# A change to a kernel

A Trainium2 kernel in Tile. Each change is traced through the code before it is run; then its result is given, and at the end why.

## The inputs

From the reference program:

~~~python
D_MODEL = 1024
BATCH = 1
SEQ = 2048
DEPTH = 2
N_MIXERS = 2
N_GLA = (DEPTH + 1) // N_MIXERS
N_RWKV = DEPTH // N_MIXERS
GLA_HEADS = 4
GLA_KEY_WIDTH = D_MODEL // 2
GLA_VAL_WIDTH = D_MODEL
GLA_DK = GLA_KEY_WIDTH // GLA_HEADS
GLA_DV = GLA_VAL_WIDTH // GLA_HEADS
GLA_GATE_RANK = 16
GLA_GATE_NORMALIZER = 16.0
GLA_CHUNK = 64
GLA_IN = 2 * GLA_KEY_WIDTH + 2 * GLA_VAL_WIDTH + GLA_GATE_RANK
RWKV_HEAD = 64
RWKV_WIDTH = D_MODEL
RWKV_HEADS = RWKV_WIDTH // RWKV_HEAD
RWKV_DECAY_RANK = 64
RWKV_ICLR_RANK = 64
RWKV_IN = 4 * RWKV_WIDTH + RWKV_DECAY_RANK + RWKV_ICLR_RANK
RMS_EPS = 1e-6
GN_EPS = 64e-5
kernel_name = "hybrid_gla_rwkv7_interleaved"
_first_inputs = setup_inputs
_narrow_inputs = setup_inputs
~~~

The reference program's inputs, by name, type and shape:

~~~text
x: float32 [1, 2048, 1024]
gla_pre_norm: float32 [1, 1024]
gla_w_in: float32 [1, 1024, 3088]
gla_w_alpha_up: float32 [1, 16, 512]
gla_b_alpha: float32 [1, 512]
gla_head_norm: float32 [1, 256]
gla_w_out: float32 [1, 1024, 1024]
gla_post_norm: float32 [1, 1024]
rwkv_pre_norm: float32 [1, 1024]
rwkv_w_in: float32 [1, 1024, 4224]
rwkv_mu: float32 [1, 4224]
rwkv_w0: float32 [1, 1024]
rwkv_w_decay_up: float32 [1, 64, 1024]
rwkv_a0: float32 [1, 1024]
rwkv_w_iclr_up: float32 [1, 64, 1024]
rwkv_k_k: float32 [1, 1024]
rwkv_k_a: float32 [1, 1024]
rwkv_r_k: float32 [1, 16, 64]
rwkv_ln_w: float32 [1, 1024]
rwkv_ln_b: float32 [1, 1024]
rwkv_w_out: float32 [1, 1024, 1024]
rwkv_post_norm: float32 [1, 1024]
~~~

## The kernel

This version passes the check below. Parts that the changes do not touch are left out, as marked.

~~~python
import heapq
import math
from contextlib import ExitStack
from types import SimpleNamespace
import concourse.bass as bass
import concourse.tile as tile
from concourse import mybir
from concourse._compat import with_exitstack
F32 = mybir.dt.float32
F32R = mybir.dt.float32r
AF = mybir.ActivationFunctionType
ALU = mybir.AluOpType
PSUM = bass.MemoryType.PSUM
DRAM = bass.MemoryType.DRAM
P = 128
T = 2048
# ... lines 17 to 19 left out
NH = T // HALF
TB = 512
NTB = HALF // TB
C = 64
NC_ = TB // C
GH, GDK, GDV = 4, 128, 256
SC = 128
NS = TB // SC
# ... lines 28 to 32 left out
        "gla_post_norm", "rwkv_pre_norm", "rwkv_w_in", "rwkv_mu", "rwkv_w0", "rwkv_w_decay_up", "rwkv_a0",
        "rwkv_w_iclr_up", "rwkv_k_k", "rwkv_k_a", "rwkv_r_k", "rwkv_ln_w", "rwkv_ln_b", "rwkv_w_out",
        "rwkv_post_norm"]
_OUTS = [((1, T, D), "float32")]
def _places(*groups):
    res = {}
    for name, p in groups:
        res.update((f"{name}{j}", q) for j, q in enumerate(p)) if isinstance(p, tuple) else res.update({name: p})
    return res
class Trunk:
    def __init__(self, ctx, tc, ins, out):
        self.tc, self.nc, self.i, self.out = tc, tc.nc, ins, out
        self.sb = ctx.enter_context(tc.tile_pool(name="sb", bufs=1))
        self.pp = ctx.enter_context(tc.tile_pool(name="pp", bufs=1, space=PSUM))
        self.dr = ctx.enter_context(tc.tile_pool(name="dr", bufs=1, space=DRAM))
        self.n = 0
        self.last = {}
        self.clock, self.events = None, []
# ... lines 51 to 57 stand in the diff
        return self.sb.tile([P, *shape], dt, tag=tag, name=f"{tag}_{self.n}", bufs=self.BUFS[tag])
    def const(self, name, shape, dt=F32):
        return self.sb.tile(shape, dt, tag=name, name=name, bufs=1)
    def ps(self, tag, shape):
        self.n += 1
        return self.pp.tile(shape, F32, tag=tag, name=f"ps_{tag}_{self.n}", bufs=self.PB[tag])
    def put(self, name, fn, base=None):
        if self.clock is None:
            fn()
            return
        self.n += 1
        t = (self.clock if base is None else base) + self.PLACE[name]
        heapq.heappush(self.events, (t, self.n, fn))
    def run(self, until):
        while self.events and self.events[0][0] < until:
            self.clock, _, fn = heapq.heappop(self.events)
            fn()
        self.clock = until
    def mm(self, out, lhsT, rhs, start=True, stop=True):
        return self.nc.tensor.matmul(out, lhsT, rhs, start=start, stop=stop)
    def order(self, key, ins):
        prev = self.last.get(key)
        if prev is not None:
            self.tc.add_manual_dep(ins.ins, prev.ins.name,
                                   mybir.DependencyInfo(mybir.DependencyClass.NoSync, mybir.DependencyReason.DATA),
                                   reason="accumulation groups of one bank")
        self.last[key] = ins
    def mm3(self, out, lh, ll, rh, rl, nk, lsel, rsel, key=None, first=True, last=True):
        n = 3 * nk
        j = 0
        for k in range(nk):
            for a, b in ((lh, rh), (lh, rl), (ll, rh)):
                ins = self.mm(out, lsel(a, k), rsel(b, k), start=first and j == 0, stop=last and j == n - 1)
                if key is not None:
                    self.order(key, ins)
                j += 1
    def blocksum(self, out, hi, lo):
        self.mm(out, self.bo, hi, stop=False)
        self.mm(out, self.bo, lo, start=False)
    def split(self, src, hi, lo, quick=False):
        g = self.nc.gpsimd
        if not quick:
            g.tensor_scalar(hi, src, 1.0, 0.0, op0=ALU.mult, op1=ALU.add)
# ... lines 101 to 103 left out
        for c in (slice(0, n), slice(n, 2 * n)):
            self.nc.scalar.copy(hi[:, c], src[:, c])
            self.nc.vector.tensor_sub(lo[:, c], src[:, c], hi[:, c].bitcast(F32))
    def wfetch(self, src, a, b, quick=False, more=None, tags=("wh", "wl", None)):
# ... lines 108 to 111 left out
        st = self.t(tags[2] or ("ws", "Ti")[self.raws % 2], 1024)[:, :w]
        V = lambda t: t.rearrange("p (k c) -> p k c", k=a)
        nc.sync.dma_start(V(st)[:, :, 0:b], src.rearrange("(k p) c -> p k c", p=P))
        if more is not None:
            nc.sync.dma_start(V(st)[:, :, b:], more.rearrange("(k p) c -> p k c", p=P))
        def split():
            hi, lo = (self.t(t, 1024, dt=F32R)[:, :w] for t in tags[:2])
            if quick is not None:
                self.split(st, hi, lo, quick)
                return V(hi), V(lo)
            def part(c):
                c = slice(c * w // 3, (c + 1) * w // 3)
                nc.scalar.copy(hi[:, c], st[:, c])
                nc.gpsimd.tensor_sub(lo[:, c], st[:, c], hi[:, c].bitcast(F32))
            return V(hi), V(lo), [lambda c=c: part(c) for c in range(3)]
        return split
    def eighths(self, src, done, then):
# ... lines 129 to 131 left out
        def load(k):
            st = self.t("qs", TB)
            self.nc.sync.dma_start(st, src[k * P:(k + 1) * P, :])
            def high():
                self.nc.scalar.copy(hi[:, k, :], st)
                self.put("part.low", low)
            def low():
                self.nc.vector.tensor_sub(lo[:, k, :], st, hi[:, k, :].bitcast(F32))
                then()
            self.put("part.high", high)
        return [lambda k=k: load(k) for k in range(NK)]
    def setup(self, ahead=True):
        nc, i = self.nc, self.i
        g = nc.gpsimd
        if ahead:
            staged = [self.t("A", D) for _ in range(4)]
            gb = [self.t("bv", TB) for _ in range(2)]
# ... lines 149 to 153 left out
        ident = self.ident = self.const("ident", [P, P])
        g.memset(ident, 0.0)
        g.affine_select(out=ident, in_=ident, compare_op=ALU.not_equal, fill=1.0, base=0, pattern=[[-1, P]],
                        channel_multiplier=1)
        cc = self.cc = self.const("cc", [P, 6])
        for j, v in enumerate((1.0, 15 * math.log(2.0), GN_EPS, -0.5)):
            g.memset(cc[:, j:j + 1], v)
        self.one, self.c15, self.geps, self.nhalf = (cc[:, j:j + 1] for j in range(4))
# ... lines 162 to 165 left out
        self.ys = [[self.dr.tile([D, TB], F32, tag=f"ys_{l}_{q}", name=f"ys_{l}_{q}", bufs=1)
                    for q in range(NH * NTB)] for l in range(2)]
    def constants(self):
        nc, g, ident = self.nc, self.nc.gpsimd, self.ident
        mk = self.mask = self.const("mask", [P, P])
# ... lines 171 to 188 left out
        for h in (0, 64):
            g.tensor_scalar(cen[h:h + 64, h:h + 64], ident[h:h + 64, h:h + 64], 1.0, -1.0 / 64, op0=ALU.mult,
                            op1=ALU.add)
# ... lines 192 to 194 left out
        X = mybir.AxisListType.X
        nc.vector.tensor_reduce(m4q, ident.rearrange("p (q r c) -> p q r c", q=4, r=4), axis=X, op=ALU.add)
        nc.vector.tensor_reduce(m4, m4q.rearrange("p q r -> p r q"), axis=X, op=ALU.add)
        nc.vector.tensor_reduce(id32, ident.rearrange("p (q j) -> p j q", q=4), axis=X, op=ALU.add)
        m2 = self.m2 = self.const("m2", [P, 2])
        nc.vector.tensor_reduce(m2, m4.rearrange("p (u h) -> p u h", u=2), axis=X, op=ALU.add)
        mask16 = self.mask16 = self.const("mask16", [P, 32])
        g.memset(mask16[:, 16:32], 0.0)
        nc.vector.tensor_reduce(mask16[:, 0:1], id32[:, 16:32], axis=X, op=ALU.add)
        nc.vector.tensor_copy(mask16[:, 1:16], mask16[:, 0:1].broadcast_to([P, 15]))
# ... lines 205 to 207 left out
        self.Q = [self.t(t, GDV) for t in ("Tl", "TD", "TT", "wt")]
# ... lines 209 to 212 left out
    def params(self):
        nc, i = self.nc, self.i
        rows = self.t("L", 1024)
        vecs = [("mu", i["rwkv_mu"], 33), ("w0", i["rwkv_w0"], 8), ("a0", i["rwkv_a0"], 8), ("kk", i["rwkv_k_k"], 8),
                ("ka", i["rwkv_k_a"], 8), ("rk", i["rwkv_r_k"], 8), ("lw", i["rwkv_ln_w"], 8),
                ("lb", i["rwkv_ln_b"], 8), ("ba", i["gla_b_alpha"], 4), ("gh", i["gla_head_norm"], 2)]
        tot = sum(v[2] for v in vecs)
# ... lines 220 to 226 left out
        tp = self.ps("tp", [P, 512])
        nc.tensor.transpose(tp[:, 0:tot], rows[0:tot, 0:P], self.ident[0:tot, 0:tot])
        prm = self.const("prm", [P, tot])
        nc.vector.tensor_copy(prm, tp[:, 0:tot])
# ... lines 231 to 234 left out
        for dst, src, bias in (("omu", "mu", 1.0), ("nw0", "w0", 0.0), ("na0", "a0", 0.0), ("oka", "ka", 1.0)):
            nc.vector.tensor_scalar(self.v[dst], self.v[src], -1.0, bias, op0=ALU.mult, op1=ALU.add)
    def yrows(self, layer, half, j):
        q, c = divmod(8 * half + j, 4)
        return self.ys[layer][q][:, c * P:(c + 1) * P]
    def rstd(self, ss, n):
        nc = self.nc
        w = ss.shape[1]
        u = self.t("s1", 8)
        nc.vector.tensor_scalar(u[:, 0:w], ss, 1.0 / n, RMS_EPS, op0=ALU.mult, op1=ALU.add)
        r = self.t("s1", 8)
        nc.gpsimd.tensor_tensor(r[:, 0:w], u[:, 0:w], self.nhalf.broadcast_to([P, w]), op=ALU.pow)
        return r[:, 0:w]
    def norms(self, src, gb, done, staged=None):
# ... lines 249 to 253 left out
        if staged is None:
            pair = [self.t("A", D) for _ in range(2)]
        def square(j):
# ... lines 257 to 261 left out
            ss = self.t("s1", 8)
            ins = nc.scalar.activation(lo[:, :, j * P:(j + 1) * P], xt.rearrange("p (k c) -> p k c", k=NK), AF.Square,
                                       accum_out=ss[:, 0:1])
            if staged is None:
                self.order("start", ins)
            xts[j], rs[j] = xt, self.rstd(ss[:, 0:1], D)
        def scale(j):
            for kg in range(2):
                c2 = slice(kg * TB, (kg + 1) * TB)
                nc.vector.scalar_tensor_tensor(xts[j][:, c2], xts[j][:, c2], rs[j], gb[kg], op0=ALU.mult, op1=ALU.mult)
        def turn(j, kg):
            cols = slice(j * P, (j + 1) * P)
            tp = self.ps("tp", [P, 4, P])
            for k in range(4):
                nc.tensor.transpose(tp[:, k, :], xts[j][:, (kg * 4 + k) * P:(kg * 4 + k + 1) * P], self.ident)
            o = hi[:, kg * 4:kg * 4 + 4, cols]
            res = nc.scalar.copy(o, tp)
            nc.vector.tensor_sub(lo[:, kg * 4:kg * 4 + 4, cols], tp, o.bitcast(F32))
            return res
        return square, scale, turn
    def prenorm(self, src, gb, done):
        square, scale, turn = self.norms(src, gb, done)
        square(0)
        scale(0)
        for j in range(4):
            if j < 3:
                square(j + 1)
                scale(j + 1)
            for kg in range(2):
                yield self.PRE[0] + self.PRE[1] * (2 * j + kg)
                turn(j, kg)
    def acc(self, py, y, W):
        for k in range(NK):
            if k % 2 == 0:
                yield
            for m, (a, b) in enumerate(((0, 0), (0, 1), (1, 0))):
                self.mm(py, y[a][:, k, :], W[b][:, k, :], start=k == 0 and m == 0, stop=k == NK - 1 and m == 2)
    def outfirst(self, j, y, W):
        py = self.ps("pj", [P, TB])
        yield from self.acc(py, y, W)
        o = self.t(("kx", "rx")[j % 2], TB)
        self.nc.scalar.copy(o, py)
        self.nc.sync.dma_start(self.raw[j * P:(j + 1) * P, :], o)
    def outproj(self, take, W, g, res, dst, raw=None, g2=None, h2=None):
# ... lines 306 to 311 left out
        for ch, t in enumerate(gb2):
            nc.sync.dma_start(t, g2[0, c2(ch)].partition_broadcast(P))
        def finish(half, j, py, ss):
# ... lines 315 to 332 left out
            for ch in range(2):
                nc.vector.scalar_tensor_tensor(hs[ch], xt[ch], r, gb2[ch], op0=ALU.mult, op1=ALU.mult)
                tp = self.ps("ch", [P, 4, P])
# ... lines 336 to 344 left out
        for grp in groups:
            py = {}
# ... lines 347 to 362 left out
    def layer1out(self, x):
# ... lines 364 to 366 left out
        for ch in range(2):
            rh = self.t("R", NK, TB, dt=F32R)
            rl = self.t("R", NK, TB, dt=F32R)
            for k in range(NK):
                st = self.t(("kx", "rx")[k % 2], TB)
# ... lines 372 to 389 left out
        for _ in proj:
# ... lines 391 to 402 left out
        a(o, o, AF.Exp, scale=-1.0)
# ... lines 404 to 455 left out
    def load_alpha(self, h):
        us = self.t("us", 2, P)
        for r in (0, 16, 32):
            self.nc.sync.dma_start(us[r:r + 16, 0, :], self.i["gla_w_alpha_up"][0, :, h * P:(h + 1) * P])
        up = self.uh[0:48, 0, :]
# ... lines 461 to 463 left out
    def start(self, proj, norms, load, fetched, loaded):
        square, scale, turn = norms
# ... lines 466 to 514 left out
    def gla_proj(self, u, half, h, nxt, tbs, hT, take, ads, res):
# ... lines 516 to 528 left out
        def face(tb):
            tp = self.ps("tp", [P, NS, SC])
# ... lines 531 to 536 left out
            pz = self.ps("tp", [P, TB])
# ... lines 538 to 572 left out
        for tb, o in zip(tbs, res):
            v = o[2] = self.t("A", NS, GDV)
            pv = [self.ps(t, [P, w]) for t in ("ch", "ch", "pj", "pj")]
# ... lines 576 to 597 left out
        for which in self.feats(h, (2, 3, 4, 5)):
            W = take()
            for tb, o in zip(tbs, res):
# ... lines 601 to 607 left out
                else:
                    if u % 2 == 0:
                        if b == 0:
                            sg = self.t("ra", 2, TB)
# ... lines 612 to 617 left out
    def gla_rec(self, half, h, tb, span, q, k, v, sg, f):
        nc = self.nc
        at = lambda p: span[0] + span[1] * p
        Q = self.Q[h]
        yield at(self.REC[0])
        pt = self.ps("tp", [P, NS, SC])
# ... lines 624 to 635 left out
        pa = self.ps("tp", [P, NS, SC])
# ... lines 637 to 645 left out
        def pair(tag, x):
            t = self.t(tag, 2, GDV, dt=F32R)
            nc.scalar.copy(t[:, 0], x)
            (nc.vector if tag == "wa" else nc.gpsimd).tensor_sub(t[:, 1], x, t[:, 0].bitcast(F32))
            return t[:, 0], t[:, 1]
        def three(out, a, b, start, stop, key=None):
            for j, (x, y) in enumerate(((0, 0), (0, 1), (1, 0))):
                ins = self.mm(out, a[x], b[y], start=start and j == 0, stop=stop and j == 2)
                if key is not None:
                    self.order(key, ins)
        Qb = self.t("BK", 2, GDV)
        Qf = self.t("y", 2, GDV)
        Qn = Qb[:, 1, :]
        nc.gpsimd.tensor_scalar(Qn, Q, f[:, 4:5], 0.0, op0=ALU.mult, op1=ALU.add)
        og = [self.t("BK", 2, GDV) for _ in range(2)]
        ss = self.t("s1", 8)
        po = None
        Qhl, vhl = pair("wa", Qn), pair("qs", v[:, 0, :])
        for n in range(NS):
            yield at(self.REC[2] + self.REC[3] * n)
            if n % 2 == 0:
                po = self.ps(("y", "x")[n // 2], [P, 2, GDV])
            key = po.tensor.name
            pS = self.ps("tp", [P, GDV])
            three(pS, (kh[:, n, :], kl[:, n, :]), vhl, True, True)
            ab = [((atth[:, n, :], attl[:, n, :]), vhl), ((qh[:, n, :], ql[:, n, :]), Qhl)]
            for j, (a, b) in enumerate(reversed(ab) if n == 0 else ab):
                three(po[:, n % 2, :], a, b, j == 0, j == 1, key)
            if n < NS - 1:
                vhl = pair(("S", "qs")[n % 2], v[:, n + 1, :])
            nc.gpsimd.tensor_scalar(Qf[:, n % 2, :], Qn, f[:, n:n + 1], 0.0, op0=ALU.mult, op1=ALU.add)
            Qn = Q if n == NS - 1 else Qb[:, n % 2, :]
            nc.vector.scalar_tensor_tensor(Qn, pS, f[:, n:n + 1], Qf[:, n % 2, :], op0=ALU.mult, op1=ALU.add)
# ... lines 679 to 687 left out
        for b in range(2):
            yield at(self.REC[4] + self.REC[5] * b)
            pt = self.ps("tp", [P, NS, SC])
            for n in range(NS):
                nc.tensor.transpose(pt[:, n, :], og[n // 2][:, n % 2, b * P:(b + 1) * P], self.ident)
            oT = self.t(("sq", "BK")[b], TB)
            nc.vector.scalar_tensor_tensor(oT, pt.rearrange("p a b -> p (a b)"), self.v["gh"][:, b:b + 1], sg[b],
# ... lines 695 to 697 left out
    def shifted(self, name, pp, blk, o, then):
# ... lines 699 to 701 left out
        def last():
            nc.vector.scalar_tensor_tensor(o, pp, self.v["omu"][:, blk:blk + 1], ts[:, 0:TB], op0=ALU.mult, op1=ALU.add)
            if then is not None:
                then()
            self.put(name + ".carry", lambda: nc.gpsimd.tensor_scalar(cr, ts[:, TB:TB + 1], 1.0, 0.0, op0=ALU.mult,
                                                                      op1=ALU.add))
        def previous():
            nc.scalar.activation(ts[:, 1:TB + 1], pp, AF.Copy, scale=self.v["mu"][:, blk:blk + 1])
            self.put(name + ".sum", last)
        nc.gpsimd.tensor_scalar(ts[:, 0:1], cr, 1.0, 0.0, op0=ALU.mult, op1=ALU.add)
        self.put(name + ".mu", previous)
    def projw(self, name, hT, W, blk, o, then=None):
        pp = self.ps("pj", [P, TB])
        for k in range(NK):
            if k % 2 == 0:
                yield
            for m, (a, b) in enumerate(((0, 0), (0, 1), (1, 0))):
                self.mm(pp, W[a][:, k, :], hT[b][:, k, :], start=k == 0 and m == 0, stop=k == NK - 1 and m == 2)
        self.shifted(name, pp, blk, o, then)
    def lowrank(self, o, res):
        nc = self.nc
        H = (slice(0, 64), slice(64, 128))
        z = o[0:64, :]
        def tanh1():
            nc.scalar.activation(z, z, AF.Exp, scale=-2.0)
            self.put("tanh2", tanh2)
        def tanh2():
            nc.vector.tensor_scalar(z, z, 1.0, None, op0=ALU.add)
# ... lines 730 to 733 left out
        def tanh4():
            nc.vector.tensor_scalar(z, z, 2.0, -1.0, op0=ALU.mult, op1=ALU.add)
            self.put("high", high)
        def high():
            res.extend(self.t(t, TB, dt=F32R) for t in ("xw", "xa"))
            for h, x in zip(H, res):
                nc.scalar.copy(x[h], o[h])
            self.put("low", low)
        def low():
            for h, x in zip(H, res):
                nc.vector.tensor_sub(o[h], o[h], x[h].bitcast(F32))
            self.put("swap", swap)
        def swap():
            ps = self.ps("tp", [P, TB])
            for h in range(2):
                self.mm(ps[H[1 - h]], self.ident[H[h], H[h]], o[H[h]])
            self.put("face", lambda: face(ps))
        def face(ps):
            nc.scalar.copy(res[0][H[1]], ps[H[1]])
            nc.vector.tensor_copy(res[1][H[0]], ps[H[0]])
        self.put("tanh1", tanh1)
    def load_up(self, hp):
        i = self.i
        us = self.up = self.t("us", 2, P)
        for b, w in enumerate((i["rwkv_w_decay_up"], i["rwkv_w_iclr_up"])):
            for h in (0, 64):
                self.nc.sync.dma_start(us[h:h + 64, b, :], w[0, :, hp * P:(hp + 1) * P])
    def split_up(self, j):
        g, us = self.nc.gpsimd, self.up
        if j == 0:
            g.tensor_scalar(self.uh, us, 1.0, 0.0, op0=ALU.mult, op1=ALU.add)
            return
        for b in range(2):
            q = slice(64 * b, 64 * b + 64)
# ... lines 768 to 770 left out
    EARLY = 2
    SPAN = (0.6, 1, 1)
    END = (12, 12, 12, 12)
    def rwkv(self, g, out):
        nc, i = self.nc, self.i
        w, wo = i["rwkv_w_in"][0], i["rwkv_w_out"][0]
        off = dict(kx=8, rx=0, vx=16, sg=24, wa=32)
        steps = [(half, hp, tb) for half in range(NH) for tb in range(NTB) for hp in range(NHP)]
        N = len(steps)
        hT, W, tiles, parts = [], [], {}, []
        keys, blocks = [], []
        for n in range(-1, N + 1):
            m = n + 1
            if m < N:
                keys += [("wa", m)] * (m % NHP == 0) + [("kx", m), ("rx", m), ("vx", m)]
            if n >= N - 1:
                keys += [("out", j) for j in ((0, 1), (2, 3))[n - N + 1]]
            sg = n if n < self.EARLY else n - 1
            keys += [("sg", sg)] * (n >= 0 and (n == 0 or sg >= self.EARLY or n < self.EARLY))
# ... lines 790 to 798 left out
        def fetch():
            nxt.raw = None
            if blocks:
                src, a, b, quick = (*blocks.pop(0), False)[:4]
                st = self.t("ws", 1024)
                nc.sync.dma_start(st.rearrange("p (k c) -> p k c", k=a), src.rearrange("(k p) c -> p k c", p=P))
                nxt.raw = st, quick
        def split(name):
            if nxt.raw is None:
                return
            st, quick = nxt.raw
            pair = []
            ready.append(pair)
            def high():
                hi, lo = (self.t(t, 1024, dt=F32R) for t in ("wh", "wl"))
                pair.extend(x.rearrange("p (k c) -> p k c", k=NK) for x in (hi, lo))
                if quick:
                    self.split(st, hi, lo, True)
                    fetch()
                else:
                    nc.gpsimd.tensor_scalar(hi, st, 1.0, 0.0, op0=ALU.mult, op1=ALU.add)
                    self.put(name + ".low", lambda: low(hi, lo))
            def low(hi, lo):
                nc.gpsimd.tensor_sub(lo, st, hi.bitcast(F32))
                fetch()
            if quick:
                high()
            else:
                self.put(name + ".high", high)
        def more():
            if parts and len(blocks) < 25:
                self.put("part", parts.pop(0))
        def take(name="out"):
            split(name)
            if parts and len(blocks) >= 25 and len(blocks) % self.EVERY == 0:
                self.put("part", parts.pop(0))
            return ready.pop(0)
        def stream():
            for name, m in keys:
# ... lines 838 to 840 left out
                half, hp, tb = steps[m]
                blk = off[name] + (hp if name != "wa" else 0)
# ... lines 843 to 848 left out
                if name == "sg" and (m == 0 or hp == NHP - 1):
# ... lines 850 to 852 left out
                    else:
                        ch = q - NH * NTB
                        parts.extend(self.eighths(wo[:, ch * TB:(ch + 1) * TB], W, more))
# ... lines 856 to 859 left out
        for m, t in enumerate(self.first):
            k = slice(2 * m, 2 * m + 2)
            nc.scalar.copy(hi[:, k, :], t)
            (nc.gpsimd if m == 3 else nc.vector).tensor_sub(lo[:, k, :], t, hi[:, k, :].bitcast(F32))
        self.S = self.t("S", NHP, C)
        nc.gpsimd.memset(self.S, 0.0)
        self.ul = self.t("ul", 2, P, dt=F32R)
        for b in range(2):
            q = slice(64 - 64 * b, 128 - 64 * b)
            nc.gpsimd.tensor_scalar(self.ul[q, b, :], self.ident[q, :], 0.0, 0.0, op0=ALU.mult, op1=ALU.add)
        self.Ti = self.t("Ti", NC_, 2 * C)
        nc.gpsimd.memset(self.Ti, 0.0)
# ... lines 872 to 878 left out
        for _ in range(4 * 4 + 1):
            next(filler)
        self.clock = 0.0
        with self.tc.manual_schedule(engines={mybir.EngineType.PE, mybir.EngineType.DVE, mybir.EngineType.Activation,
                                              mybir.EngineType.Pool}):
            for n in range(N + 3):
                cnt = (12 if n == self.EARLY else 16) + self.MORE[n % NHP] * (n < N - NHP) if n + 1 < N else self.END[n + 1 - N]
                names = [f"f{c}" for c in range(16) if cnt > 12 or c % 4 != 3] + [f"e{c}" for c in range(cnt - 16)]
                for f in names:
                    self.put(f, lambda: next(filler, None), n)
                if n < N:
                    half, hp, tb = steps[n]
                    nx = steps[n + 1][1] if n + 1 < N else None, steps[n + 2][1] if n + 2 < N else None
                    self.step(n, half, hp, tb, tiles["x", n - hp], nx, tiles)
                self.run(n + 1)
            self.run(N + 9)
        self.clock = None
# ... lines 896 to 911 stand in the diff
        ("inv_t", 1.4268), ("inv_tt", 1.5042), ("inv_tt2", 1.7010), ("k_mul", 0.3125), ("k_rate", 0.2612),
# ... lines 913 to 938 stand in the diff
    PRE = 0.2, 0.1
    def merge(self, *gens):
        act = [[next(g, None), j, g] for j, g in enumerate(gens)]
        while True:
            act = [a for a in act if a[0] is not None]
            if not act:
                return
            a = min(act, key=lambda a: (int(a[0] * self.SLOTS + 1e-6), a[1]))
            a[0] = next(a[2], None)
    def step(self, n, half, hp, tb, wa, nx, tiles):
        nc = self.nc
        act, dve, pool = nc.scalar, nc.vector, nc.gpsimd
        col = lambda name: self.v[name][:, hp:hp + 1]
        V3 = lambda a: a.rearrange("p (c t) -> p c t", c=NC_)
        f1 = lambda a: a.rearrange("p c t -> p (c t)")
        H = (slice(0, 64), slice(64, 128))
        hf = [slice(j * NC_ // 2, (j + 1) * NC_ // 2) for j in range(2)]
        put = lambda name, fn: self.put(name, fn, n)
        T = SimpleNamespace()
        def piece(fn):
            put(fn.__name__, fn)
        def pieces(count):
            return lambda fn: [put(f"{fn.__name__}{j}", lambda j=j: fn(j)) for j in range(count)]
        @piece
        def zero():
            T.s = self.t("s", NC_, C + 1)
            pool.memset(T.s[:, :, 0:1], 0.0)
            T.s1 = T.s[:, :, 1:C + 1]
        @piece
        def pw():
            T.pw = self.ps("tp", [P, TB])
            for u in (self.uh, self.ul):
                self.mm(T.pw, u[:, 0, :], wa[0], start=u is self.uh, stop=u is self.ul)
        @piece
        def s_exp():
            act.activation(T.s1, V3(T.pw), AF.Exp, scale=-1.0, bias=col("nw0"))
        @piece
        def s_ln():
            act.activation(T.s1, T.s1, AF.Ln, bias=self.one)
        @piece
        def s_inv():
            act.activation(T.s1, T.s1, AF.Exp, scale=-1.0)
        @piece
        def scan():
            T.ep = self.t("ce", NC_, C + 1)
            dve.tensor_tensor_scan(f1(T.ep), self.m520, f1(T.s), 0.0, op0=ALU.mult, op1=ALU.add)
        @piece
        def e_minus():
            T.em = V3(f1(T.s)[:, 0:TB])
            act.activation(T.em, T.ep[:, :, 1:C + 1], AF.Exp, scale=KAPPA)
        @piece
        def e_plus():
            act.activation(f1(T.ep), f1(T.ep), AF.Exp, scale=-KAPPA)
        @piece
        def ends():
            T.pc = self.t("cs", 8)
            pool.tensor_scalar(T.pc, T.ep[:, :, C], 1.0, 0.0, op0=ALU.mult, op1=ALU.add)
        @piece
        def pa():
            T.pa = self.ps("tp", [P, TB])
            for u in (self.uh, self.ul):
                self.mm(T.pa, u[:, 1, :], wa[1], start=u is self.uh, stop=u is self.ul)
# ... lines 1001 to 1006 left out
        def a_exp():
            T.a = self.t("a", TB)
            act.activation(T.a, T.pa, AF.Exp, scale=-1.0, bias=col("na0"))
        @piece
        def a_ln():
            act.activation(T.a, T.a, AF.Ln, bias=self.one)
        @piece
        def a_inv():
            act.activation(T.a, T.a, AF.Exp, scale=-1.0)
        @pieces(2)
        def ae(j):
            if j == 0:
                T.ae = [self.t(t, NC_ // 2, C) for t in ("TD", "TT")]
            pool.tensor_tensor(T.ae[j], V3(T.a)[:, hf[j]], T.em[:, hf[j]], op=ALU.mult)
        @piece
        def k_rate():
            pool.tensor_scalar(T.a, T.a, col("ka"), col("oka"), op0=ALU.mult, op1=ALU.add)
# ... lines 1024 to 1028 left out
        def kk():
            T.kk = self.t("kkx", TB)
            pool.tensor_scalar(T.kk, tiles["kx", n], col("kk"), 0.0, op0=ALU.mult, op1=ALU.add)
# ... lines 1032 to 1043 left out
        def pn():
            T.pn = self.ps("tp", [P, TB])
            self.blocksum(T.pn, T.hl[:, 0, :], T.hl[:, 1, :])
        @piece
        def n_ln():
            act.activation(T.sq, T.pn, AF.Ln, scale=2.0 ** 30)
        @piece
        def n_exp():
            act.activation(T.sq, T.sq, AF.Exp, scale=-0.5, bias=self.c15)
# ... lines 1053 to 1056 left out
        def bk_k():
            T.bk = self.t("bk", NC_, 3 * C)
            dve.tensor_mul(T.bk[:, :, C:2 * C], V3(T.k), T.em)
        @piece
        def ra_a():
            T.ra = self.t("ra", NC_, 2 * C)
            dve.tensor_mul(T.ra[:, :, 0:C], V3(T.kk), T.ep[:, :, 0:C])
        @pieces(2)
        def bk_b(j):
            dve.scalar_tensor_tensor(T.bk[:, hf[j], 0:C], V3(T.kk)[:, hf[j]], -1.0, T.ae[j], op0=ALU.mult, op1=ALU.mult)
        @piece
        def bk_copy():
            act.copy(T.bk[64:128, :, 2 * C:], T.bk[64:128, :, 0:C])
            T.lh = T.bk[H[0], :, 0:2 * C], T.bk[H[1], :, C:3 * C]
        @piece
        def ra_r():
            T.r = tiles["rx", n]
            pool.tensor_tensor(T.ra[:, :, C:], V3(T.r), T.ep[:, :, 1:C + 1], op=ALU.mult)
        @pieces(2)
        def pv(j):
            if j == 0:
                T.pv = self.ps("tp", [P, NC_ // 2, 2, C])
                T.v = tiles["vx", n]
            for j in (2 * j, 2 * j + 1):
                self.mm(T.pv[:, j], T.v[:, 2 * j * C:2 * (j + 1) * C], self.cen)
        @pieces(2)
        def ve(cg):
            if cg == 0:
                T.ve = [self.t("ve", 4, 2, C) for _ in range(2)]
            v = T.ve[cg]
            for e in range(2):
                for h in range(2):
                    act.copy(v[H[1 - h], e::2, h, :], T.pv[H[e], 2 * cg:2 * cg + 2, h, :])
# ... lines 1090 to 1092 left out
        @piece
        def r_high():
            T.rh = self.t("kkx", TB, dt=F32R)
            act.copy(T.rh, T.r)
        @piece
        def r_low():
            T.rl = self.t("s", TB, dt=F32R)
            dve.tensor_sub(T.rl, T.r, T.rh.bitcast(F32))
        @piece
        def pb():
            T.pb = self.ps("tp", [P, TB])
            self.blocksum(T.pb, T.rh, T.rl)
        @piece
        def bonus():
            T.bv = self.t("bv", TB)
            dve.tensor_mul(T.bv, T.pb, T.v)
        @pieces(4)
# ... lines 1110 to 1116 stand in the diff
                T.pA[cg] = [self.ps("tp", [P, 4, 2 * C]) for _ in range(2)]
            for c in (2 * j, 2 * j + 1):
                for h in range(2):
                    self.mm(T.pA[cg][h][:, c % 4, :], T.lh[h][:, c, :], T.ra[H[h], c, :])
# ... lines 1121 to 1127 stand in the diff
            if j == 0:
                T.AD = self.t("AD", 16, 2, NC_)
# ... lines 1130 to 1136 stand in the diff
                T.pB = [self.ps("tp", [P, NC_, C]) for _ in range(2)]
            for c in range(4 * j, 4 * j + 4):
                for h in range(2):
                    nc.tensor.transpose(T.pB[h][:, c, :], T.lh[h][:, c, :], self.ident[H[h], H[h]])
        @pieces(2)
        def tokens(h):
            if h == 0:
                T.BK = [self.t("BK", 4, 2, C) for _ in range(2)]
            for cg in range(2):
                act.copy(T.BK[cg][:, :, h, :], T.pB[h][:, cg * 4:cg * 4 + 4, :])
        @piece
        def lanes():
            L = self.t("L", 1024)
            T.L = L[:, 0:512].rearrange("p (t s) -> p t s", t=16)
            T.M = L[:, 512:768].rearrange("p (t s) -> p t s", t=16)
            T.E = L[:, 768:1024].rearrange("p (i m) -> p i m", i=32)
            dve.transpose(T.L, T.AD.rearrange("p t u c -> p (t u) c").unsqueeze(2).broadcast_to([P, 32, 2, NC_]))
        @pieces(2)
        def pick(u):
            if u == 0:
                dve.tensor_scalar(T.M, T.L[:, :, 0:16], self.m2[:, 0:1], None, op0=ALU.mult)
            else:
                dve.scalar_tensor_tensor(T.M, T.L[:, :, 16:32], self.m2[:, 1:2], T.M, op0=ALU.mult, op1=ALU.add)
        @pieces(28)
        def elim(j):
            s = 1 + j // 2
            m = 15 - s
            if j % 2 == 0:
                T.u = self.t("pp", 72)[:, 0:m * s].rearrange("p (t j) -> p t j", t=m)
                dve.tensor_mul(T.u, T.M[:, s + 1:16, s:s + 1].broadcast_to([P, m, s]),
                               T.M[:, s:s + 1, 0:s].broadcast_to([P, m, s]))
# ... lines 1168 to 1170 left out
        def unit_diag():
            pool.memset(T.M.rearrange("p t s -> p (t s)")[:, 0:256:17], 1.0)
        @pieces(4)
        def spread(j):
            half, u = divmod(j, 2)
            o, x, k = T.E[:, 16 * u:16 * u + 16, :], T.M[:, :, 8 * half:8 * half + 8], self.m4[:, 2 * u + half:2 * u + half + 1]
            if half == 0:
                dve.tensor_scalar(o, x, k, None, op0=ALU.mult)
            else:
                dve.scalar_tensor_tensor(o, x, k, o, op0=ALU.mult, op1=ALU.add)
        @piece
        def inv_t():
            T.TD = self.t("TD", NC_, 32)
            dve.transpose(T.TD.rearrange("p c (r m) -> p m r c", r=4), T.E.rearrange("p i m -> p m i"))
        @piece
        def inv_tt():
            T.TT = self.t("TT", NC_, 32)
            dve.transpose(f1(T.TT), f1(T.TD))
        @piece
        def pL():
            T.pL = self.ps("x", [P, NC_, 32])
            for c in range(NC_):
# ... lines 1193 to 1199 stand in the diff
            dve.tensor_mul(T.W, T.pL, self.mask16.unsqueeze(1).broadcast_to([P, NC_, 32]))
        @piece
        def pM():
            T.pM = self.ps("x", [P, NC_, 32])
            for c in range(NC_):
                for q in range(4):
                    q = slice(32 * q, 32 * q + 32)
                    self.mm(T.pM[q, c, :], T.TT[q, c, :], T.W[q, c, :])
        @piece
        def inv_add():
            dve.tensor_add(T.TD, T.pM, T.TD)
        @piece
        def inv_tt2():
            dve.transpose(f1(T.TT), f1(T.TD))
        @piece
        def pW():
            T.pW = self.ps("x", [P, NC_, 32])
# ... lines 1217 to 1223 stand in the diff
                T.wt = self.t("wt", NC_, 32)
            a1 = slice(64 * h + 32, 64 * h + 64)
            act.copy(T.wt[a1], T.pW[a1])
        @pieces(4)
        def Ti(q):
            b = slice(32 * q, 32 * q + 32)
            if q < 2:
                act.copy(self.Ti[b, :, b], T.TD[b])
            else:
                pool.tensor_scalar(self.Ti[b, :, b], T.TD[b], 1.0, 0.0, op0=ALU.mult, op1=ALU.add)
        @piece
        def pT():
            T.pT = self.ps("x", [P, NC_, 32])
            for c in range(NC_):
                for h in range(2):
                    a1 = slice(64 * h + 32, 64 * h + 64)
                    self.mm(T.pT[a1, c, :], T.TT[a1, c, :], T.wt[a1, c, :])
        @pieces(2)
        def Tl(h):
# ... lines 1243 to 1253 stand in the diff
                T.X0 = self.t("sq", 4, 2 * C)
            if j == 2:
# ... lines 1256 to 1262 stand in the diff
            if cg:
                T.pX1 = pX
            else:
                T.pX0 = pX
# ... lines 1267 to 1324 stand in the diff
            act.activation(T.y2, T.y, AF.Square)
        @piece
        def y_high():
            T.yh = self.t("sq", TB, dt=F32R)
            act.activation(T.yh, T.y, AF.Square)
        @piece
        def y_low():
            T.yl = self.t("a", TB, dt=F32R)
            dve.tensor_sub(T.yl, T.y2, T.yh.bitcast(F32))
        @piece
        def pg():
            T.pg = self.ps("ch", [P, TB])
            self.blocksum(T.pg, T.yh, T.yl)
        @piece
        def g_ln():
            act.activation(T.y2, T.pg, AF.Ln, scale=1.0 / C, bias=self.geps)
        @piece
        def g_exp():
            act.activation(T.y2, T.y2, AF.Exp, scale=-0.5)
        @piece
        def y_norm():
            pool.tensor_tensor(T.y, T.y, T.y2, op=ALU.mult)
        @piece
        def y_bonus():
            dve.scalar_tensor_tensor(T.y, T.y, col("lw"), T.bv, op0=ALU.mult, op1=ALU.add)
        @piece
        def sg_exp():
            T.g = tiles["sg", n]
            act.activation(T.y2, T.g, AF.Exp, scale=-1.0)
        @piece
        def sg_ln():
            act.activation(T.y2, T.y2, AF.Ln, bias=self.one)
        @piece
        def sg_inv():
            act.activation(T.y2, T.y2, AF.Exp, scale=-1.0)
        @piece
        def sg_mul():
            pool.tensor_tensor(T.g, T.g, T.y2, op=ALU.mult)
        @piece
        def y_gate():
            dve.scalar_tensor_tensor(T.g, T.y, col("lb"), T.g, op0=ALU.add, op1=ALU.mult)
            nc.sync.dma_start(self.ys[1][NTB * half + tb][hp * P:(hp + 1) * P, :], T.g)
# ... lines 1367 to 1391 left out
~~~

## The check

Each version is built for the chip and then run in the instruction-level simulator with its race detector on. The run must end, and the outputs must be finite and agree with the reference within bounds. A version can fail by a data race, a semaphore race, a deadlock, NaN or inf, wrong values, a read of memory that it has not written, or a refusal by the build. The simulator fills memory that was never written with NaN and refuses most reads of bytes that still belong to an earlier tile. Tile gives a tile its slot at its first write; tiles of one tag take their slots in the order in which the code first writes them, while other ready work may be reordered; a deadlock over slots is found when the kernel is built.

## Change 1, to the kernel above

~~~diff
--- before.py
+++ after.py
@@ -51,7 +51,7 @@
         self.raws = 0
     BUFS = dict(R=4, S=1, ul=1, ws=1, Ti=1, wh=2, wl=2, qs=1, A=5, ra=3, ve=5, BK=4, bk=1, kx=2, rx=2, vx=2, sg=2, bv=3, ts=1, s=1, ce=1,
                 a=1, kkx=1, sq=1, y=1, AD=1, L=1, Tl=1, TD=1, TT=1, pp=1, wt=1, wa=1, xw=1, xa=1, us=1,
-                st=4, cs=4, s1=8)
+                cs=4, s1=8)
     PB = dict(pj=2, tp=2, x=1, ch=2, y=1)
     def t(self, tag, *shape, dt=F32):
         self.n += 1
@@ -896,16 +896,15 @@
         for _ in filler:
             pass
     END = (12, 12, 12, 12)
-    PLACE = _places(
-        ("TX", (1.9642, 1.9856, 2.2823, 2.3628)), ("Ti", (1.7211, 1.8763, 1.6703, 1.9007)), ("Tl", (1.8994, 1.8838)),
+    PLACE = _places( ("Ti", (1.7211, 1.8763, 1.6703, 1.9007)), ("Tl", (1.8994, 1.8838)),
         ("X", (1.7106, 1.7241, 1.6413, 1.9238)), ("a_exp", 0.1197), ("a_inv", 0.1681), ("a_ln", 0.1216),
-        ("ae", (0.1924, 0.2177)), ("alpha", (1.8582, 1.9247, 2.3329, 2.1147)), ("bk_b", (0.4215, 0.4536)),
+        ("ae", (0.1924, 0.2177)), ("bk_b", (0.4215, 0.4536)),
         ("bk_copy", 0.4550), ("bk_k", 0.3998), ("bonus", 1.0840), ("diag", (0.6751, 0.7248, 0.7507, 0.7475)),
         ("e", (0.3702, 0.1433, 0.4119, 0.3762)), ("e_minus", 0.1244), ("e_plus", 0.2538),
         ("elim", (0.8700, 0.8890, 0.8899, 0.8950, 0.8963, 0.9509, 0.9536, 0.9633, 0.9637, 0.9830, 1.0073, 1.0099,
           1.0675, 1.0742, 1.1112, 1.1136, 1.1287, 1.1307, 1.1308, 1.1347, 1.1495, 1.1496, 1.1617, 1.1898, 1.1903,
           1.2292, 1.2729, 1.2730)),
-        ("ends", 0.4197), ("ev", (2.0257, 2.1421, 2.2822, 2.3566, 2.4895, 2.6762, 2.7407, 2.8442)),
+        ("ends", 0.4197),
         ("f", (0.1851, 0.0000, 0.1017, 0.6747, 0.3522, 0.8974, 0.4961, 0.4790, 0.6567, 0.3299, 0.4693, 0.2685,
           0.7641, 0.2393, 0.8354, 1.1372)),
         ("face", 0.0152), ("g_exp", 3.6018), ("g_ln", 3.5776), ("high", 0.0429), ("inv_add", 1.6624),
@@ -913,26 +912,28 @@
         ("kk", 0.0000), ("kk_high", 0.2197), ("kk_low", 0.2613), ("kk_sq", 0.2037), ("kx.carry", 0.0000),
         ("kx.high", 0.0333), ("kx.low", 0.0090), ("kx.mu", 0.0000), ("kx.sum", 0.0925), ("lanes", 0.7937),
         ("low", 0.1144), ("low16", 1.4848), ("mask", (0.6106, 0.6639, 0.7474, 0.7436)), ("n_exp", 0.3252),
-        ("n_ln", 0.3236), ("next_state", (2.0869, 2.2337, 2.3229, 2.4517, 2.5656, 2.7072, 2.7806, 3.0673)),
+        ("n_ln", 0.3236),
         ("out.high", 0.0681), ("out.low", 0.0065), ("pA", (0.5597, 0.5762, 0.6998, 0.6999)), ("pB", (0.7726, 0.8133)),
-        ("pL", 1.4802), ("pM", 1.6082), ("pS", (2.0839, 2.1967, 2.3133, 2.4004, 2.5610, 2.6770, 2.7713, 2.8443)),
+        ("pL", 1.4802), ("pM", 1.6082),
         ("pT", 1.8743), ("pW", 1.7057), ("pX", (1.9072, 2.0258)), ("pa", 0.1004), ("part", 0.0158),
-        ("part.high", 0.1685), ("part.low", 0.0069), ("pb", 0.9748),
-        ("pe", (1.9641, 2.1317, 2.2414, 2.3499, 2.4894, 2.6092, 2.7138, 2.7895)), ("pg", 3.5349),
+        ("part.high", 0.1685), ("part.low", 0.0069), ("pb", 0.9748), ("pg", 3.5349),
         ("pick", (0.8325, 0.8476)), ("pn", 0.3124), ("pv", (0.1330, 0.2176)), ("pw", 0.0000), ("r_high", 0.5036),
         ("r_low", 0.7926), ("r_mul", 0.4681), ("ra_a", 0.4276), ("ra_r", 0.4661), ("rx.carry", 0.0791),
         ("rx.high", 0.0388), ("rx.low", 0.0414), ("rx.mu", 0.0264), ("rx.sum", 0.0900), ("s_exp", 0.0737),
         ("s_inv", 0.1069), ("s_ln", 0.1015), ("scan", 0.1217), ("sg.carry", 0.0037), ("sg.high", 0.0510),
         ("sg.low", 0.0981), ("sg.mu", 0.1311), ("sg.sum", 0.0444), ("sg_exp", 3.7623), ("sg_inv", 3.7631),
         ("sg_ln", 3.7630), ("sg_mul", 3.8291),
-        ("sp", (1.8477, 2.1139, 2.2822, 2.3505, 2.5049, 2.6862, 2.7138, 2.8313)),
         ("spread", (1.2802, 1.2833, 1.4209, 1.2856)), ("state", 1.4350), ("swap", 0.3499), ("tanh1", 0.0548),
         ("tanh2", 0.1303), ("tanh3", 0.0000), ("tanh4", 0.0103), ("tokens", (0.8611, 0.9166)), ("unit", 0.4181),
         ("unit_diag", 1.0995), ("up", (0.5939, 0.6638, 0.9101)), ("ve", (0.3293, 0.4031)), ("vx.carry", 0.0949),
         ("vx.high", 0.0035), ("vx.low", 0.1693), ("vx.mu", 0.0639), ("vx.sum", 0.0403), ("wa.carry", 0.0000),
         ("wa.high", 0.0479), ("wa.low", 0.0106), ("wa.mu", 0.0761), ("wa.sum", 0.0037), ("wt", (1.8476, 1.8477)),
-        ("y_bonus", 3.7435), ("y_copy", 3.0224), ("y_gate", 3.9107), ("y_high", 3.4326), ("y_low", 3.4564),
-        ("y_norm", 3.6978), ("y_sq", 3.4327), ("zero", 0.0000),
+        ("y_bonus", 3.7435), ("y_copy", (2.94, 2.97)), ("y_gate", 3.9107), ("y_high", 3.4326), ("y_low", 3.4564),
+        ("y_norm", 3.6978), ("y_sq", 3.4327), ("zero", 0.0000), ("Z", (2.03, 2.06)), ("alpha", (1.93, 1.94, 1.95, 1.96)),
+        ("eye", (1.935, 1.945, 1.955, 1.965)), ("turn", (2.0, 2.04)), ("turned", (2.02, 2.05)),
+        ("pG", (2.07, 2.08, 2.12, 2.13)), ("G", (2.09, 2.10, 2.14, 2.15)),
+        ("pS", (2.11, 2.2, 2.3, 2.4, 2.5, 2.6, 2.7, 2.8)), ("next_state", (2.12, 2.21, 2.31, 2.41, 2.51, 2.61, 2.71, 2.81)),
+        ("py", (2.93, 2.96)),
     )
     SLOTS = 16
     REC = 0.09, 0.15, 0.35, 0.13, 0.9, 0.05
@@ -1110,7 +1111,7 @@
         def pA(j):
             cg = j // 2
             if j == 0:
-                T.A = [self.t("A", 4, 2, 2 * C) for _ in range(2)]
+                T.A = [self.t("A", 4, 2, 2, C) for _ in range(2)]
             if j == 0:
                 T.pA = {}
             if j % 2 == 0:
@@ -1121,7 +1122,8 @@
         @pieces(4)
         def mask(j):
             cg, h = divmod(j, 2)
-            dve.tensor_mul(T.A[cg][:, :, h, :], T.pA[cg][h], self.mask.unsqueeze(1).broadcast_to([P, 4, 2 * C]))
+            V = lambda a: a.rearrange("p c (b t) -> p c b t", b=2)
+            dve.tensor_mul(T.A[cg][:, :, :, h, :], V(T.pA[cg][h]), V(self.mask.unsqueeze(1).broadcast_to([P, 4, 2 * C])))
         @pieces(4)
         def diag(j):
             cg, h = divmod(j, 2)
@@ -1130,7 +1132,7 @@
             for b in range(2):
                 q = slice(64 * h + 32 * b, 64 * h + 32 * b + 32)
                 act.copy(T.AD[q, :, :, cg * 4:cg * 4 + 4].rearrange("p t u c -> p c u t"),
-                         T.A[cg][q, :, h, 32 * b:32 * b + 32].rearrange("p c (u t) -> p c u t", u=2))
+                         T.A[cg][q, :, 0, h, 32 * b:32 * b + 32].rearrange("p c (u t) -> p c u t", u=2))
         @pieces(2)
         def pB(j):
             if j == 0:
@@ -1193,7 +1195,7 @@
                 for h in range(2):
                     for b in range(2):
                         q = slice(64 * h + 32 * b, 64 * h + 32 * b + 32)
-                        self.mm(T.pL[q, c, :], T.A[c // 4][q, c % 4, h, 32 * b:32 * b + 32], T.TD[q, c, :])
+                        self.mm(T.pL[q, c, :], T.A[c // 4][q, c % 4, 0, h, 32 * b:32 * b + 32], T.TD[q, c, :])
         @piece
         def low16():
             T.W = self.t("Tl", NC_, 32)
@@ -1217,7 +1219,7 @@
             for c in range(NC_):
                 for h in range(2):
                     a0, a1 = slice(64 * h, 64 * h + 32), slice(64 * h + 32, 64 * h + 64)
-                    self.mm(T.pW[a1, c, :], T.A[c // 4][a0, c % 4, h, 32:64], T.TD[a0, c, :])
+                    self.mm(T.pW[a1, c, :], T.A[c // 4][a0, c % 4, 0, h, 32:64], T.TD[a0, c, :])
         @pieces(2)
         def wt(h):
             if h == 0:
@@ -1243,11 +1245,6 @@
             a1 = slice(64 * h + 32, 64 * h + 64)
             act.copy(self.Ti[a1, :, 64 * h:64 * h + 32], T.pT[a1])
         @pieces(4)
-        def alpha(j):
-            cg, h = divmod(j, 2)
-            pool.tensor_scalar(T.A[cg][H[h], :, h, 0:C], T.ra[H[h], cg * 4:cg * 4 + 4, 0:C], 1.0, 0.0, op0=ALU.mult,
-                               op1=ALU.add)
-        @pieces(4)
         def X(j):
             cg, h = divmod(j, 2)
             if j == 0:
@@ -1256,7 +1253,7 @@
                 T.X1 = self.t("a", 4, 2 * C)
             X = T.X1 if cg else T.X0
             act.copy(X[H[h], :, 0:C], T.BK[cg][H[h], :, h, :])
-            act.copy(X[H[h], :, C:], T.A[cg][H[h], :, h, C:])
+            act.copy(X[H[h], :, C:], T.A[cg][H[h], :, 1, h, :])
         @pieces(2)
         def pX(cg):
             pX = self.ps("x", [P, 4, 2 * C])
@@ -1267,58 +1264,70 @@
             X = T.X1 if cg else T.X0
             for cc in range(4):
                 self.mm(pX[:, cc, :], self.Ti[:, 4 * cg + cc, :], X[:, cc, :])
+        @pieces(2)
+        def Z(cg):
+            T.Z[cg] = T.X1 if cg else T.X0
+            act.copy(T.Z[cg], T.pX1 if cg else T.pX0)
         @pieces(4)
-        def TX(j):
+        def alpha(j):
             cg, h = divmod(j, 2)
-            pX = T.pX1 if cg else T.pX0
-            act.copy(T.BK[cg][H[h], :, h, :], pX[H[h], :, 0:C])
-            act.copy(T.A[cg][H[h], :, h, C:], pX[H[h], :, C:])
-        T.S, T.sp, T.pe, T.pS = {0: self.S[:, hp, :]}, {}, {}, {}
+            pool.tensor_scalar(T.A[cg][H[h], :, :, h, :], T.ra[H[h], cg * 4:cg * 4 + 4, :].rearrange("p c (b t) -> p c b t", b=2), 1.0, 0.0, op0=ALU.mult, op1=ALU.add)
+        @pieces(4)
+        def eye(j):
+            cg, h = divmod(j, 2)
+            pool.tensor_scalar(T.BK[cg][H[h], :, h, :], self.ident[H[h], H[h]].unsqueeze(1).broadcast_to([64, 4, C]), 1.0,
+                               0.0, op0=ALU.mult, op1=ALU.add)
+        @pieces(2)
+        def turn(cg):
+            T.pt[cg] = self.ps("tp", [P, 4, 2, C])
+            for cc in range(4):
+                nc.tensor.transpose(T.pt[cg][:, cc], T.A[cg][:, cc, 0].rearrange("p h t -> p (h t)"), self.ident)
+        @pieces(2)
+        def turned(cg):
+            act.copy(T.A[cg][:, :, 0], T.pt[cg])
+        @pieces(4)
+        def pG(j):
+            cg = j // 2
+            if j % 2 == 0:
+                T.pG[cg] = [self.ps("tp", [P, 4, 2 * C]) for _ in range(2)]
+            for cc in (2 * (j % 2), 2 * (j % 2) + 1):
+                for h in range(2):
+                    self.mm(T.pG[cg][h][:, cc, :], T.A[cg][H[h], cc, 0].rearrange("p h t -> p (h t)"), T.Z[cg][H[h], cc, :])
+        @pieces(4)
+        def G(j):
+            cg, h = divmod(j, 2)
+            for o, x in ((T.BK[cg][:, :, h, :], slice(0, C)), (T.A[cg][:, :, 1, h, :], slice(C, 2 * C))):
+                dve.tensor_add(o, T.pG[cg][h][:, :, x], o)
+        T.Z, T.pt, T.pG, T.pS, T.py = {}, {}, {}, {}, {}
         @piece
         def state():
-            act.copy(T.ve[0][H[0], 0, 0, :], T.S[0][H[0]])
-            act.copy(T.ve[0][H[1], 0, 1, :], T.S[0][H[1]])
-        @pieces(NC_)
-        def sp(c):
-            T.sp[c] = self.t("st", C)
-            pool.tensor_scalar(T.sp[c], T.S[c], T.pc[:, c:c + 1], 0.0, op0=ALU.mult, op1=ALU.add)
-        @pieces(NC_)
-        def pe(c):
-            cg, cc = divmod(c, 4)
-            T.pe[c] = self.ps("ch", [P, C])
-            for h in range(2):
-                self.mm(T.pe[c][H[h]], T.A[cg][:, cc, h, 0:C], T.ve[cg][:, cc, h, :])
-        @pieces(NC_)
-        def ev(c):
-            cg, cc = divmod(c, 4)
-            act.copy(T.ve[cg][H[0], cc, 0, :], T.pe[c][H[0]])
-            act.copy(T.ve[cg][H[1], cc, 1, :], T.pe[c][H[1]])
+            act.copy(T.ve[0][H[0], 0, 0, :], self.S[H[0], hp, :])
+            act.copy(T.ve[0][H[1], 0, 1, :], self.S[H[1], hp, :])
         @pieces(NC_)
         def pS(c):
             cg, cc = divmod(c, 4)
-            T.pS[c] = self.ps("ch", [P, C])
-            for h in range(2):
-                self.mm(T.pS[c][H[h]], T.BK[cg][:, cc, h, :], T.ve[cg][:, cc, h, :])
-            if c == 0:
-                T.py = self.ps("y", [P, NC_, C])
-            key = T.py.tensor.name
-            for h in range(2):
-                self.order((key, h), self.mm(T.py[H[h], c, :], T.S[c][H[h]], T.ra[H[h], c, C:], stop=False))
-            for h in range(2):
-                self.order((key, h), self.mm(T.py[H[h], c, :], T.ve[cg][:, cc, h, :], T.A[cg][:, cc, h, C:], start=False))
+            T.pS[c] = self.ps("ch", [P, 2, C])
+            self.mm(T.pS[c], T.BK[cg][:, cc], T.ve[cg][:, cc])
         @pieces(NC_)
         def next_state(c):
-            p_c = T.pc[:, c:c + 1]
-            if c < NC_ - 1:
-                v = T.ve[(c + 1) // 4][:, (c + 1) % 4]
-                for h in range(2):
-                    dve.scalar_tensor_tensor(v[H[h], h, :], T.pS[c][H[h]], p_c[H[h]], T.sp[c][H[h]], op0=ALU.mult, op1=ALU.add)
-            T.S[c + 1] = self.t("st", C) if c < NC_ - 1 else self.S[:, hp, :]
-            dve.scalar_tensor_tensor(T.S[c + 1], T.pS[c], p_c, T.sp[c], op0=ALU.mult, op1=ALU.add)
-        @piece
-        def y_copy():
-            T.y = self.t("y", TB)
-            act.copy(T.y, f1(T.py))
+            for h in range(2):
+                o = T.ve[(c + 1) // 4][H[h], (c + 1) % 4, h, :] if c < NC_ - 1 else self.S[H[h], hp, :]
+                x, k = T.pS[c][H[h], h, :], T.pc[H[h], c:c + 1]
+                if h == 0:
+                    dve.tensor_scalar(o, x, k, None, op0=ALU.mult)
+                else:
+                    act.activation(o, x, AF.Copy, scale=k)
+        @pieces(2)
+        def py(cg):
+            T.py[cg] = self.ps("y", [P, 4, 2, C])
+            for cc in range(4):
+                self.mm(T.py[cg][:, cc], T.ve[cg][:, cc], T.A[cg][:, cc, 1])
+        @pieces(2)
+        def y_copy(cg):
+            if cg == 0:
+                T.y = self.t("y", TB)
+            for h in range(2):
+                act.copy(V3(T.y)[H[h], cg * 4:cg * 4 + 4], T.py[cg][H[h], :, h, :])
         @piece
         def y_sq():
             T.y2 = self.t("ce", TB)
~~~

### Trace

1. Hunks in order.
- `BUFS`: tag `st` is dropped.
- `PLACE`: `TX`, `ev`, `pe`, `sp` go. `Z`, `eye`, `turn`, `turned`, `pG`, `G`, `py` come. `alpha`, `pS`, `next_state` and `y_copy` get new times.
- `pA`/`mask`/`diag`/`pL`/`pW`/`X`: A changes from [P,4,2(h),2C] to [P,4,2(block),2(h),C], tag `A`, bufs 5.
- `TX` becomes `Z`, copied back into the X tiles (tags `sq`, `a`). `alpha` now copies both blocks. `eye` writes identity into BK.
- `turn` and `pG` use PSUM tag `tp` (bufs 2). `G` adds into BK and A.
- `sp`, `pe`, `ev` are removed. `pS` is one 128x128 matmul per chunk on `ch`. `next_state` is split between DVE (h=0) and ACT (h=1). `py` is two tiles on `y`.

2. Is the algebra right? Rows H[h] of ve hold the state and rows H[1-h] hold V. The old path formed e = A0ᵀ·ve and then BKᵀ over (e, V). The new lhsT is (identity, K) + A0·Z on all 128 rows, and `alpha` puts ra's a-part in rows H[h] of A0. `turn` transposes [P,(h t)] to [(h t),P], so `A[H[h], cc, 0]` is [64,128] and `Z[H[h], cc, :]` is [64,128], giving [128,128]. The y path is the same with ra's r-part in block 1. The decay p_c multiplies the whole of pS, identity term included, which matches p_c·(S + ...). The values agree.

3. Are overwritten bytes read first? `X` reads `A[H[h],:,1,h,:]` last at 1.9238, and `alpha` overwrites from 1.93. `X` also reads BK rows H[h] before `eye` at 1.935. `pL` (1.4802) and `pW` (1.7057) read block 0 earlier. `pG` (2.07) follows `turned` (2.02, 2.05) and `Z` (2.03, 2.06). Emission order covers these reads.

4. PSUM sizes and operands: [P,4,2C] fp32 is 2048 bytes, one bank; `pS[c]` is 512 bytes. The two row tiles of `pG` go to separate tiles, hence separate banks. DVE `tensor_add` has one PSUM input, and Pool's new instructions read SBUF only. All of this is legal.

5. Tag `x`, bufs 1: pX(1) is emitted at 2.0258 but pX0's reader Z(0) only at 2.03. PE then waits for an ACT copy that needs only pX(0), already issued. That is a stall. It turns into a cycle only if ACT waits on later PE work in between, and no printed piece does.

6. Tag `tp`, bufs 2, near an integer clock: pb of step n+1 (0.9748) is held until `bonus` (DVE, 1.0840). turn(0) of step n and pw of step n+2 tie at the integer. The lower counter puts turn(0) first. turned(0) at .02 frees its slot for pw. turn(1) at .04 then finds pb and pw live. s_exp (.0737) sits behind turned(1) (.05) on ACT, so only `bonus` can free a slot. The printed DVE pieces before it (elim 10 to 13) need no later ACT or PE work; part of elim is left out. A `part.high`/`part.low` pair falling between .05 and .084 would close a cycle, but its timing rests on unseen lines. This is tight and not proven fatal.

7. SBUF tag `ve`, bufs 5. Each step first writes ve[0] in ve(0) at 0.3293 and ve[1] in ve(1) at 0.4031. Before the change the last reader of ve[0] was pS(3) at 2.4004, with `py` formed inside pS. Now `self.mm(T.py[cg][:, cc], T.ve[cg][:, cc], T.A[cg][:, cc, 1])` reads ve[0] at 2.93 and ve[1] at 2.96.
Count with n=0 in clock units: step 0 writes at .3293 and .4031, step 1 at 1.3293 and 1.4031, step 2 at 2.3293. That is five live tiles. Step 2's ve(1) at 2.4031 is the sixth, and the earliest to be freed is step 0's ve[0]. In the old code that was freed by 2.4004, just before 2.4031, which explains bufs=5. Now it waits for py(0) at 2.93.

8. Can PE reach py(0) while ACT stands at ve(1)? `manual_schedule` names PE, DVE, Activation and Pool, and the pieces are emitted by clock, so each of these queues follows the emitted order. On PE, pS(4) at 2.5 comes before py(0) at 2.93. pS(4) reads `T.ve[1][:, 0]`, whose half H[1] is written by next_state(3) for h=1: `act.activation(o, x, AF.Copy, scale=k)` at 2.41. That ACT instruction sits behind ve(1) at 2.4031, since ve(1) is `act.copy(v[...], T.pv...)`. The chain is: ACT ve(1) of step 2 → PE py(0) of step 0 → PE pS(4) of step 0 → ACT next_state(3) of step 0 → behind ACT ve(1) of step 2. The cycle closes.

9. Could some reader order loosen it? Slots are given in first-write order and no other `ve` tile is free: step 0's ve[1] is needed until py(1) at 2.96, and step 1's pair is younger. N is 64 steps (2·2·8 with NHP 8), so step 2 exists and the overlap is met at the first steady trip.

10. Tag `A`, bufs 5, has the same growth. Step 2's mask(2) at 2.7474 (DVE; mask(3) at 2.7436 writes the same cg=1 tile slightly earlier) is the sixth tile. A[0] of step 0 is now read by py(0) at 2.93. PE meets pB at 2.7726 first, and pB needs `tp` slots still held by pA's cg=1 pair until those masks run. This is a second cycle, independent of the first.

11. BK, bufs 4: step 2's tokens at 2.8611 and 2.9166 come after pS(7) at 2.8, the last reader of step 0's BK[1]. PSUM `y`, bufs 1: y_copy(0) at 2.94 frees it before py(1) at 2.96. Both tags close.

12. Weighing: arithmetic and operands hold. The moved last read of ve, against five slots and with half of `next_state` on ACT, gives a wait cycle on every schedule that keeps the emitted order. It is met first, with A's behind it, and `tp` is only a risk. The forecast is a deadlock over slots, most likely reported at build.

Verdict before the run: it deadlocks (chance of passing: 5 in 100).

### Result

The version deadlocked.

~~~text
DeadlockException: Deadlock detected!
Tile qs_2435_10454 (needed by I-10455, InstDMACopy from kernel.py::134) is waiting for a slot of tag 'qs' of pool 'sb' (bufs=1); all of that tag's slots are held by qs_2367_10180.
Tile us_2472_10669 (needed by I-10670, InstDMACopy from kernel.py::760) is waiting for a slot of tag 'us' of pool 'sb' (bufs=1); all of that tag's slots are held by us_2166_10128.
Tile ws_2412_10343 (needed by I-10344, InstDMACopy from kernel.py::804) is waiting for a slot of tag 'ws' of pool 'sb' (bufs=1); all of that tag's slots are held by ws_2374_10198.
Tile a_2382_10239 (needed by I-10240, InstActivation from kernel.py::1010) is waiting for a slot of tag 'a' of pool 'sb' (bufs=1); all of that tag's slots are held by a_2135_9961.
Tile ps_tp_2384_10242 (needed by I-10244, InstMatmult from kernel.py::77) is waiting for a slot of tag 'tp' of pool 'pp' (bufs=2); all of that tag's slots are held by ps_tp_2379_10223, ps_tp_2383_10241.
If the tiles on a line above must be live at the same time, raise bufs= for their tag or give some of them another tag.
  line 1397, in kernel: with tile.TileContext(nc, schedule_with_timeline_sim=True) as tc:
~~~

## Trying a fix

Line 1010 is `a_exp`; line 77 is `mm`. a_2135 is the older step's `T.X1`, which `Z` now keeps alive until `pG(2)` and `pG(3)` at 2.12 and 2.13. The step two later emits `pa` at .1004 (ps_tp_2379) and `a_exp` at .1197 (a_2382). `pG(2)` gets ps_tp_2383 but lacks ps_tp_2384. Thus `a_exp` waits for `pG`, and `pG` waits for `pa`'s reader, `a_exp`. The qs, us and ws waits likely follow. The new `PLACE` times set it off. Both `pG` pairs must fit between `bonus` (.0840) and `pa`. The same slip recurs: `turn` meets `pb` and `pw`, `Z(0)` trails `pX(1)`, and `py(0)` holds `ve` (steps 7, 8) and `A` (step 10). Retiming fixes all without extra memory.

~~~diff
--- before.py
+++ after.py
@@ -930,9 +930,9 @@
         ("wa.high", 0.0479), ("wa.low", 0.0106), ("wa.mu", 0.0761), ("wa.sum", 0.0037), ("wt", (1.8476, 1.8477)),
         ("y_bonus", 3.7435), ("y_copy", (2.94, 2.97)), ("y_gate", 3.9107), ("y_high", 3.4326), ("y_low", 3.4564),
-        ("y_norm", 3.6978), ("y_sq", 3.4327), ("zero", 0.0000), ("Z", (2.03, 2.06)), ("alpha", (1.93, 1.94, 1.95, 1.96)),
-        ("eye", (1.935, 1.945, 1.955, 1.965)), ("turn", (2.0, 2.04)), ("turned", (2.02, 2.05)),
-        ("pG", (2.07, 2.08, 2.12, 2.13)), ("G", (2.09, 2.10, 2.14, 2.15)),
+        ("y_norm", 3.6978), ("y_sq", 3.4327), ("zero", 0.0000), ("Z", (1.97, 2.06)), ("alpha", (1.93, 1.932, 1.934, 1.936)),
+        ("eye", (1.935, 1.945, 1.955, 1.965)), ("turn", (1.94, 1.95)), ("turned", (1.945, 1.955)),
+        ("pG", (2.085, 2.086, 2.092, 2.093)), ("G", (2.088, 2.09, 2.095, 2.097)),
         ("pS", (2.11, 2.2, 2.3, 2.4, 2.5, 2.6, 2.7, 2.8)), ("next_state", (2.12, 2.21, 2.31, 2.41, 2.51, 2.61, 2.71, 2.81)),
-        ("py", (2.93, 2.96)),
+        ("py", (2.35, 2.96)),
     )
     SLOTS = 16
~~~

`pG(3)` now precedes `a_exp`; each `pG` pair is drained before the next `tp` request, and `turn` fits after `tokens`. `py(0)` at 2.35 follows `next_state(2)` and precedes `ve(1)` at 2.4031, so five `ve` and five `A` tiles suffice. PSUM `y` holds until `y_copy(0)` at 2.94, before `py(1)`. No space is added. The main risk is the filler's `swap`, whose time rests partly on left-out lines, or a numerical fault not yet reached. Chance of passing: 81 in 100.

The patched version passed the check.

The run confirms that the patch cures the fault for the check; it was not run on a chip. All the retimings passed together, so those of `turn`, `Z` and `py` are not proven one by one. "Both `pG` pairs must fit" is too strong: a second slot of tag `a`, or another tag for `T.X1`, would also break the cycle if SBUF has room. "The same slip recurs" is not shown for `turn` and `Z(0)`: the failed run was blocked at `pG(2)`, which PE reaches only after `turn(1)` and `pX(1)`. The part about `swap` guessed at left-out lines. Given up is slack: PSUM `y` stays held from 2.35 to 2.94.

## Why change 1 failed

The deciding rule comes from the code and the message: a slot stays held until its tile's last reader has run, and the manually ordered queues do not step past a blocked instruction. Here the blocked writer was itself the reader that frees the PSUM slot. Before the change `pX` piece 1 at 2.0258 was the last read of `T.X1`, ahead of 2.1197, so the two uses never overlapped.

On a chip. The build stops while the instructions are being ordered, so no program exists and nothing reaches a chip.

The trace in hindsight. The forecast of a deadlock was right, but by a wrong cause: step 7's `ve` count decided it, and tag `a` was never counted.

Step 12, "It is met first", is false: the `a`/`tp` cycle closes at 2.12, before 2.4031. Its "`tp` is only a risk" is false too: `tp` is half of the cycle that closed, though through `pa` and `pG` and not through step 6's `pb` and `pw`. Step 9, "N is 64 steps (2·2·8", is false: T // TB gives 4 token blocks, which times 8 is 32. Step 2 still exists.

The `ve` and `A` cycles of steps 7 to 10 recount as printed, but no run reached them. The patched version has neither: `py(0)` at 2.35 comes before `ve(1)` at 2.4031 and before the sixth `A` tile at 2.7436.

In the trip that blocked, PE had already passed the places that steps 5 and 6 discuss, so neither closed a cycle there; for later trips they stay undecided. The patched version moves `Z(0)`, `turn` and `turned`, so its pass does not test the old order.

To carry over. When a change adds a later reader to a tile, list the writers of its tag across the overlapped steps, find by the tag's slot count the one that needs this tile's slot, and compare its time with the new last read. If that writer comes first, check whether the new reader waits, directly or through another slot or queue, for that writer or for work queued behind it. If it does, the wait is a cycle; if not, it is only a stall.
